# A change to a kernel

A Trainium2 kernel in Tile. Each change is traced through the code before it is run; then its result is given, and at the end why.

## The inputs

From the reference program:

~~~python
D_MODEL = 1024
BATCH = 1
SEQ = 256
DEPTH = 2
CHUNK = 64
GLA_HEADS = 4
GLA_DK = 64
GLA_DV = 128
GLA_RANK = 16
GLA_TAU = 16.0
RET_HEADS = 4
RET_DK = 128
RET_DV = 128
ROPE_BASE = 10000.0
D_FF = 2816
N_EXPERTS = 8
TOP_K = 2
D_FF_EXPERT = 1408
EPS = 1e-6
GLA_QK = GLA_HEADS * GLA_DK
GLA_V = GLA_HEADS * GLA_DV
RET_QK = RET_HEADS * RET_DK
RET_V = RET_HEADS * RET_DV
MIX_WIDTH = GLA_V + RET_V
IN_SPLITS = (GLA_QK, GLA_QK, GLA_V, GLA_V, GLA_RANK, RET_QK, RET_QK, RET_V, RET_V)
IN_WIDTH = sum(IN_SPLITS)
N_DENSE = (DEPTH + 1) // 2
N_MOE = DEPTH // 2
F32 = jnp.float32
GRID_W = 64
CTX_LEN = 256
N_MIXERS = 2
N_A = (DEPTH + 1) // 2
N_B = DEPTH // 2
N_MOD = 9
CONV_DIM = D_MODEL
CONV_W = 3
MLA_HEADS = 8
QK_NOPE = 128
QK_ROPE = 64
QK_HEAD = QK_NOPE + QK_ROPE
V_HEAD = 128
Q_LORA = 256
KV_LORA = 128
QK_SCALE = QK_HEAD ** -0.5
Q_BLOCK = 128
_drawn_inputs = setup_inputs
def setup_inputs(seed=0):
    out = dict(first_inputs(seed))
    for name, value in second_inputs(seed + 1).items():
        if name != "x":
            out[name + "_2"] = value
    return out
def setup_inputs(seed=0):
    import zlib
    import numpy as np
    out = dict(_drawn_inputs(seed))
    spreads = {}
    factors = {'norm_mix_g': 3.217,
     'norm_ffn_g': 2.972,
     'gla_b_alpha': 4.737,
     'gla_norm_g': 8.0,
     'ret_gn_g': 4.397,
     'ret_gn_b': 4.259,
     'ctx_2': 4.111,
     'mla_g_qa_2': 8.0,
     'mla_g_kva_2': 6.75,
     'mla_g_q_2': 8.0,
     'mla_g_k_2': 8.0}
    for name, (base, spread) in spreads.items():
        noise = np.random.default_rng([zlib.crc32(name.encode()), seed]).standard_normal(out[name].shape)
        drawn = base * np.exp(spread * noise) if base else spread * noise
        out[name] = __import__('jax').numpy.asarray(drawn.astype(out[name].dtype))
    for name, factor in factors.items():
        out[name] = (out[name] * factor).astype(out[name].dtype)
    return out
~~~

## The kernel

This version passes the check below. Parts that the changes do not touch are left out, as marked.

~~~python
from contextlib import ExitStack
import numpy as np
import concourse.bass as bass
import concourse.tile as tile
from concourse import mybir
from concourse._compat import with_exitstack
F32 = mybir.dt.float32
F32R = mybir.dt.float32r
I32 = mybir.dt.int32
AF = mybir.ActivationFunctionType
OP = mybir.AluOpType
AX = mybir.AxisListType
D = 1024
KD = 8
TOK = 256
# ... lines 16 to 25 left out
VECS = [("norm_mix_g", 16), ("norm_ffn_g", 16), ("final_g", 8), ("gla_norm_g", 8), ("ret_gn_g", 8), ("ret_gn_b", 8),
        ("g_norm_2", 48), ("sc_conv_2", 24), ("mla_g_qa_2", 2), ("mla_g_kva_2", 1), ("mla_g_q_2", 2), ("mla_g_k_2", 2),
        ("b_mod_2_0", 72), ("ada_b", 96), ("b_mod_2_1", 72), ("c", 8)]
NV = sum(n for _, n in VECS)
class Stream:
    def __init__(self, nc, raw, split, nraw, nsplit):
        self.nc, self.raw, self.split = nc, raw, split
        self.nraw, self.nsplit = nraw, nsplit
        self.units, self.steps, self.deferred, self.behind, self.lows = [], [], [], [], []
    def step(self, units, fn, late=False, after=0, keep=False):
        self.steps.append((len(self.units), len(units), fn, late, keep))
        self.units += units
# ... lines 38 to 46 stand in the diff
    def run(self):
        nc, U = self.nc, self.units
        order = [i for i, u in enumerate(U) if u[1]]
        rank = {u: r for r, u in enumerate(order)}
        raws, parts = {}, {}
        st = dict(load=0, prep=0, early=0, used=0)
        freed = [False] * len(U)
        seq, held = [], []
        for i, u in enumerate(U):
            if self.behind[i]:
                held.append([i, self.behind[i]])
                continue
            seq.append(i)
# ... lines 60 to 64 left out
        def loads():
            while st["load"] < len(U):
# ... lines 67 to 71 left out
                a, b = src.shape[1], src.shape[2]
                t = self.raw.tile([128, 2048], F32, name="raw")
                v = t[:, :a * b].rearrange("p (a b) -> p a b", a=a)
# ... lines 75 to 81 stand in the diff
                assert st["load"] > before
            v = raws.pop(i)
            a, b = v.shape[1], v.shape[2]
            layout = U[i][2] if len(U[i]) > 2 else None
            if layout is not None:
                b = layout[0]
            hi = self.split.tile([128, 2048], F32R, name="whi")
# ... lines 89 to 95 stand in the diff
                    self.lows.append(lambda ld=ld, sv=sv, hd=hd: nc.vector.tensor_sub(ld, sv, hd.bitcast(F32)))
                else:
                    nc.vector.tensor_sub(ld, sv, hd.bitcast(F32))
            parts[i] = (h, l)
            if split_later:
# ... lines 101 to 114 stand in the diff
            st["early"] = n
            st["used"] += n
# ... lines 117 to 123 stand in the diff
            loads()
            need = [i for i in range(a, a + n) if U[i][1]]
            if need:
                preps(rank[need[-1]] + 1)
                if not late:
                    preps(len(order))
            got = []
            for i in range(a, a + n):
                if U[i][1]:
                    got.append(parts.pop(i))
                else:
                    assert i in raws
                    got.append(raws.pop(i))
# ... lines 137 to 147 left out
            if late and late != "none":
                preps(len(order))
# ... lines 150 to 155 left out
class Weight:
    def __init__(self, a, ap, units):
        self.a, self.ap, self.units = a, ap, units
    def __getitem__(self, i):
        return Weight(self.a[i], self.ap, self.units)
    def unit(self, k0, k1, c0, c1):
# ... lines 162 to 164 left out
def kmajor(w, k0, k1, c0, c1):
    if isinstance(w, Weight):
        return w.unit(k0, k1, c0, c1)
    return w[k0 * 128:k1 * 128, c0:c1].rearrange("(k p) n -> p k n", p=128)
@with_exitstack
def body(ctx: ExitStack, tc: tile.TileContext, A: dict, out: bass.AP):
# ... lines 171 to 173 left out
    cst = ctx.enter_context(tc.tile_pool(name="cst", bufs=1))
    rawp = ctx.enter_context(tc.tile_pool(name="rawp", bufs=5))
    splp = ctx.enter_context(tc.tile_pool(name="splp", bufs=3))
    tmp = ctx.enter_context(tc.tile_pool(name="tmp", bufs=5))
    ctx.enter_context(tc.manual_schedule())
    S = Stream(nc, rawp, splp, 5, 3)
    mm = nc.tensor.matmul
    def bank():
        return ps_a.tile([128, 512], F32, name="acc")
    def tbank():
        return ps_t.tile([128, 512], F32, name="tb")
    def T():
        return tmp.tile([128, 512], F32, name="T")
    ident = cst.tile([128, 128], F32, name="ident")
# ... lines 188 to 206 left out
    VT = cst.tile([128, NV], F32, name="vec")
    nc.scalar.dma_start(VT, A["vecs"])
    def vc(name, i, n=1):
        return VT[:, col[name] + i:col[name] + i + n]
    nc.scalar.activation(conds[0], conds[0], AF.Silu)
    def second_conds():
        for t, name in zip(conds, ("c_2", "c_ctx_2")):
            nc.gpsimd.dma_start(t, A[name].to_broadcast([128, D]))
            nc.scalar.activation(t, t, AF.Silu)
    MOD = {}
    queue = []
    def getmod(*key):
        return MOD[key]
    def column(w, cond, bias, out, last=True):
        nc.vector.tensor_tensor_reduce(w if last else T().bitcast(mybir.dt.bfloat16), w, cond, 1.0, bias, OP.mult,
                                       OP.add, out)
    def mod_steps(key, unit, bias, nvec):
        state = {}
        def mk(u):
            def fn(raw):
                if u == 0:
                    state["m"] = cst.tile([128, nvec, KD], F32, name="mod" + "_".join(map(str, key)))
                for j in range(2):
                    m = 2 * u + j
                    for i in range(nvec):
                        column(raw[:, j], conds[i], vc(bias[0], bias[1] + m), state["m"][:, i, m:m + 1],
                               i == nvec - 1)
                if u == 3:
                    MOD[key] = state["m"]
# ... lines 236 to 252 stand in the diff
            while queue[0][1] is None:
                S.step([], queue.pop(0)[2])
            key, src, fn = queue.pop(0)
            S.step([(src, False)], fn, after=2)
    def need(key):
        while any(q[0] == key for q in queue):
            fill(1)
    def warm(n):
# ... lines 261 to 269 stand in the diff
    def rate(r):
        pace["rate"], pace["due"] = r, 0.0
    def do(fn):
        S.step([], fn)
    H = [cst.tile([128, KD, TOK], F32, name=f"H{i}") for i in range(2)]
    def rsqrt_ops(ms, n):
        y = tmp.tile([128, 32], F32, name="rs", bufs=2)[:, :n]
# ... lines 277 to 302 left out
    def bcast(dst, cols):
        for i, c in enumerate(cols):
            nc.tensor.transpose(dst[:, i * 128:(i + 1) * 128], c, ident)
    class Stat:
        def __init__(self, off):
            self.off = off
            self.s = slice(off, off + TOK)
            self.H = H[off // TOK]
            self.pend = self.R = None
# ... lines 312 to 324 left out
        def mm(self):
            self.p = tbank()
            self.sums(self.p, 0, [accs[:, self.s], self.pend])
        def sums(self, p, b0, src):
            src = [x for x in src if x is not None]
            for j, t_ in enumerate(src):
                for t in range(2):
                    mm(p[:, blk(b0 + t)], t_[:, blk(t)], ones, start=(j == 0 and t == 0 and b0 == 0),
                       stop=(j == len(src) - 1), skip_group_check=True)
# ... lines 334 to 338 left out
        def rs(self):
            for op in self.rs_ops():
                op()
        def spread(self):
            self.R = tbank()
            bcast(self.R, [self.r[:, t:t + 1].to_broadcast([128, 128]) for t in range(2)])
# ... lines 345 to 364 left out
    class Final(Stat):
        def __init__(self):
            super().__init__(0)
            self.acc2 = cst.tile([128, TOK], F32, name="acc2")
            self.sq, self.n = [], 0
# ... lines 370 to 374 left out
        def take(self):
            if self.n == 0 and self.sq:
                self.p = tbank()
            for i, sq in enumerate(self.sq):
                for t in range(2):
                    mm(self.p[:, blk(i % 2 * 2 + t)], sq[:, blk(t)], ones, start=(self.n == 0), stop=True,
                       skip_group_check=True)
                    self.n += 1
            self.sq = []
        def mm(self):
            self.take()
        def rs(self):
            v = self.p.rearrange("p (t c) -> p t c", c=128)[:, :, 0]
            ms = tmp.tile([128, 32], F32, name="ms", bufs=2)
            nc.vector.tensor_scalar(ms[:, 0:2], v[:, 0:2], 1.0 / D, EPS, op0=OP.mult, op1=OP.add)
            nc.vector.tensor_scalar(ms[:, 2:4], v[:, 2:4], 1.0 / D, None, op0=OP.mult)
            nc.vector.scalar_tensor_tensor(ms[:, 2:4], ms[:, 0:2], EPS, ms[:, 2:4], op0=OP.mult, op1=OP.add)
            self.r = rsqrt(ms[:, 0:4], 4)
        def spread(self):
            self.R = tbank()
            bcast(self.R, [self.r[:, i:i + 1].to_broadcast([128, 128]) for i in (2, 3, 0, 1)])
            nc.scalar.copy(self.acc2, self.R[:, TOK:])
# ... lines 397 to 413 left out
        mm(o, whi, xhi, start=first, stop=False, skip_group_check=True)
        mm(o, whi, xlo, start=False, stop=False, skip_group_check=True)
        mm(o, wlo, xhi, start=False, stop=last, skip_group_check=True)
    def dot_x(o, xhi, xlo, whi, wlo, first, last):
        mm(o, xhi, whi, start=first, stop=False, skip_group_check=True)
        mm(o, xhi, wlo, start=False, stop=False, skip_group_check=True)
        mm(o, xlo, whi, start=False, stop=last, skip_group_check=True)
# ... lines 421 to 427 left out
    def out_proj(st, w, nk, T_, resid, k0=0, split=False, hook=None, between=None, kouter=False, late=False):
        kg = [(max(k, 0), k + 4) for k in range(-(-nk % 4), nk, 4)]
        holds = [{}, {}]
        order = [(cg, gi) for gi in range(len(kg)) for cg in range(2)] if kouter else \
            [(cg, gi) for cg in range(2) for gi in range(len(kg))]
        if True:
            for cg, gi in order:
# ... lines 435 to 471 left out
                act([kmajor(w, k0 + ka, k0 + kb, cg * 512, cg * 512 + 512)], fn,
                    late=late if cg == 1 and gi == len(kg) - 1 else False, quiet=kouter or cg == 1 and (split or gi == len(kg) - 1))
                if between is not None and cg == 0 and gi == 0:
                    do(between)
    def swiglu(st, T_, nff, w1, w3, w2, resid, entry, gp, hook=None):
# ... lines 477 to 494 left out
                    def fn(p1, p3, n=n):
                        st["g"] = gp()
                        nh_ = T_ // TOK
                        B = [[bank() for _ in range(2)] for _ in range(nh_)]
                        def mm_half(h, kcs):
                            for kc in kcs:
                                for i, (whi, wlo) in enumerate((p1, p3)):
                                    for j in range(n):
                                        dot_w(B[h][i][:, half(j)], whi[:, kc, blk(j)], wlo[:, kc, blk(j)],
                                              st["a"][0][:, kc, half(h)], st["a"][1][:, kc, half(h)],
                                              first=(kc == 0 and j == 0), last=(kc == KD - 1))
                        entry(mm_half, lambda h: evac(B[h][0], B[h][1], 0, n, h * TOK, TOK))
# ... lines 507 to 540 left out
    def entry_of(st, stats, ab, units=2):
# ... lines 542 to 605 left out
    def mixer(l, s_in, ab, resid):
        w = A["w_in"][l]
        st, m = {}, {}
        P = {}
# ... lines 610 to 643 left out
        units = [kmajor(w, 0, KD, 1536, 1664), kmajor(w, 0, KD, 0, 256)]
        if l == 0:
# ... lines 646 to 658 left out
            def row_step(k, then=None):
                def fn(raw):
                    if k == 0:
                        xs["b"] = bank()
                    for j in range(4):
                        mm(xs["b"][32 * j:32 * j + 32, :], xs["c"][:, k, :], raw[:, 0, j * 512:(j + 1) * 512],
                           start=(k == 0), stop=(k == KD - 1), skip_group_check=True)
                    if then is not None:
                        then()
                S.step([(A["modt"][k].rearrange("p (o n) -> p o n", o=1), False)], fn)
            def keep(pa, pq):
                xs["w"] = pa, pq
            def go():
                row = T()
                nc.scalar.copy(row, xs["b"])
                p = tbank()
                for q_ in range(4):
                    nc.tensor.transpose(p[:, blk(q_)], row[:, blk(q_)], ident)
                nc.vector.tensor_add(mod.rearrange("p (j q) -> p j q", j=4),
                                     p.rearrange("p (q j i) -> p i j q", q=4, j=4)[:, 0],
                                     vc("ada_b", 0, 2 * KD).rearrange("p (j q) -> p j q", j=4))
                nc.vector.scalar_tensor_tensor(A_, A_, 1.0, vc("norm_mix_g", 0, KD), op0=OP.add, op1=OP.mult)
                for k in range(KD + 1):
                    if k < KD:
                        t = xs["t", k] = T()[:, :TOK]
                        nc.vector.tensor_scalar(t, xs["v", k], A_[:, k:k + 1], mod[:, k:k + 1], op0=OP.mult, op1=OP.add)
                        nc.scalar.copy(st["a"][0][:, k], t)
# ... lines 686 to 688 left out
                S.free(2)
                S.ahead(2)
                first_out()
            do(condition)
            for k in range(KD):
                row_step(k, {0: first_stats, 2: normed}.get(k))
                if k == 4:
                    S.step([(u, True, None) for u in units], keep, late="none", keep=True)
            do(go)
        else:
            def first(pa, pq):
# ... lines 700 to 706 stand in the diff
                    for k in range(KD):
# ... lines 708 to 715 stand in the diff
                    whi, wlo = part
                    if u == 0:
                        hold[0], hold[1] = bank(), bank()
                    for b in range(2):
                        for k in range(4):
                            kc = 4 * u + k
                            dot_x(hold[b], st["a"][0][:, kc, blk(b)], st["a"][1][:, kc, blk(b)], whi[:, k], wlo[:, k],
                                  first=(kc == 0), last=(kc == KD - 1))
# ... lines 724 to 733 stand in the diff
                mm(z[:, b * 256:(b + 1) * 256], m["ga"][0:17, blk(b)], m["wal"][0:17, :],
                   start=(b == 0), stop=True, skip_group_check=True)
            e = T()
            nc.scalar.activation(e, z, AF.Abs)
            nc.scalar.activation(e, e, AF.Exp, scale=-1.0)
            nc.scalar.activation(e, e, AF.Ln, bias=1.0)
            m["la"] = P["p"].tile([128, 512], F32, name="la")
            nc.vector.scalar_tensor_tensor(m["la"], z, 0.0, e, op0=OP.min, op1=OP.subtract)
        def b_piece():
            b = bank()
            first = True
            for t in range(2):
                for p in range(2):
                    mm(b[:, p * 256 + t * 128:p * 256 + t * 128 + 128],
                       m["la"][:, t * 256 + p * 128:t * 256 + p * 128 + 128], m["K"][:, 0:128],
                       start=first, stop=True, skip_group_check=True)
                    first = False
            mt = lambda name: P["p"].tile([128, 512], F32, name=name)
            nc.sync.dma_start(m["dec"], A["consts"][:, C_DEC:C_DEC + 1536].rearrange("p (h c) -> p h c", h=4))
            bs = T()
            nc.scalar.copy(bs, b)
            m["eb"] = mt("eb")
            enb, ed = T(), T()
# ... lines 757 to 764 left out
            m["kd"] = T()
# ... lines 766 to 773 left out
        def score_piece():
            m["S"] = P["p"].tile([128, 1536], F32, name="S")[:, 0:1024].rearrange("p (h t) -> p h t", h=2)
# ... lines 776 to 855 left out
            def fn(b, o):
                x = o.rearrange("p (h c) -> p h c", h=4)
                x1, x2 = x[:, :, 0:64], x[:, :, 64:128]
                c = trig[:, 0, b][:, None, :].to_broadcast([128, 4, 64])
                s = trig[:, 1, b][:, None, :].to_broadcast([128, 4, 64])
                ta, tb = T(), T()
                va = ta.rearrange("p (u h c) -> p u h c", u=2, h=4)
                vb = tb.rearrange("p (u h c) -> p u h c", u=2, h=4)
                nc.vector.tensor_mul(va[:, 0], x1, c)
                nc.vector.tensor_mul(va[:, 1], x2, c)
                nc.vector.tensor_mul(vb[:, 0], x2, s)
                nc.vector.tensor_mul(vb[:, 1], x1, s)
                tag = f"rq{b}" if name == "rq" else "qk"[b]
                r = P["p"].tile([128, 512], F32, name=tag).rearrange("p (h u c) -> p h u c", h=4, u=2)
                nc.gpsimd.tensor_sub(r[:, :, 0], va[:, 0], vb[:, 0])
                nc.gpsimd.tensor_add(r[:, :, 1], va[:, 1], vb[:, 1])
                m[name, b] = r.rearrange("p h u c -> p h (u c)")
            return fn
        def rot_tr(name, scale):
            def fn():
                m[name] = P["p"].tile([128, 4, 256], F32, name=f"{name}T")
                for b in range(2):
                    t = tbank()
                    for h in range(4):
                        nc.tensor.transpose(t[:, blk(h)], m[name, b][:, h], ident)
                    nc.scalar.activation(m[name][:, :, blk(b)], t.rearrange("p (h t) -> p h t", h=4), AF.Copy, scale=scale)
            return fn
        def ret_scores():
            m["sd"] = P["p"].tile([128, 1536], F32, name="S").rearrange("p (h t) -> p h t", h=4)
            for h in range(4):
                bk = bank()
                mm(bk[:, 0:256], m["rk"][:, h, 0:128], m["rq"][:, h, :], start=True, stop=True, skip_group_check=True)
                mm(bk[:, 256:384], m["rk"][:, h, 128:256], m["rq"][:, h, 128:256], start=False, stop=True,
                   skip_group_check=True)
                nc.vector.tensor_mul(m["sd"][:, h], bk[:, :384], m["dec"][:, h])
        def ret_o():
            m["or"] = P["p"].tile([128, 2, 512], F32, name="or")
            for i in range(2):
                o = bank()
                for j in range(2):
                    h = 2 * i + j
                    mm(o[:, half(j)], m["rv", 0][:, blk(h)], m["sd"][:, h, 0:256], start=(j == 0), stop=False,
                       skip_group_check=True)
                    mm(o[:, j * 256 + 128:(j + 1) * 256], m["rv", 1][:, blk(h)], m["sd"][:, h, 256:384], start=False,
                       stop=True, skip_group_check=True)
                nc.scalar.copy(m["or"][:, i], o)
        def r_center():
            for i in range(2):
                mu = bank()
# ... lines 905 to 909 left out
        def r_norm2():
            for i in range(2):
                R = tbank()
                bcast(R, [m["rrs"][:, i * 4 + t:i * 4 + t + 1].to_broadcast([128, 128]) for t in range(4)])
                t = T()
                nc.vector.tensor_mul(t, m["or"][:, i], R)
                for j in range(2):
                    h = 2 * i + j
                    v = t[:, half(j)]
                    nc.scalar.activation(v, v, AF.Identity, scale=vc("ret_gn_g", 4 * l + h), bias=vc("ret_gn_b", 4 * l + h))
                    nc.vector.tensor_mul(v, v, gated("srg", h))
                    split_to(st["g"][0][:, 4 + h], st["g"][1][:, 4 + h], v)
        def silu_to(dst, i):
            def fn(o):
                m[dst, i] = P["p"].tile([128, 512], F32, name={"sg0": "sg0", "sg2": "qf", "srg0": "kb", "srg2": "rq0"}[f"{dst}{i}"])
                nc.scalar.activation(m[dst, i], o, AF.Silu)
            return fn
        def gated(dst, hd):
            return m[dst, hd // 2 * 2][:, half(hd % 2)]
        def rv_out(b, o):
# ... lines 930 to 942 stand in the diff
        do(rot_tr("rq", 128.0 ** -0.5))
# ... lines 944 to 957 stand in the diff
        do(close_pool)
    def moe(s_in, s_out, ab, resid):
        st, m = {}, {}
        P = {}
        W1, W3, W2 = A["moe_w1"][0], A["moe_w3"][0], A["moe_w2"][0]
        U1, U3, U2 = A["u_moe_w1"][0], A["u_moe_w3"][0], A["u_moe_w2"][0]
        def begin():
            p = P["p"] = open_pool("moe")
            m["hn"] = [p.tile([128, 2, D], F32R, name=f"hn{i}") for i in range(2)]
            m["ig"] = p.tile([128, 2, 136], F32, name="ig")
            m["K"] = const(p, C_LT, C_P)
            m["slot"] = p.tile([128, 2, NE], F32, name="slot")
            q = P["q"] = open_pool("moe_a")
# ... lines 971 to 990 stand in the diff
            for k in range(KD):
                dot_w(lg[:, 0:256], m["rp"][0][:, k], m["rp"][1][:, k], st["a"][0][:, k], st["a"][1][:, k],
                      first=(k == 0), last=(k == KD - 1))
            m["lt"] = T()[0:NE, 0:256]
            nc.scalar.copy(m["lt"], lg[0:NE, 0:256])
# ... lines 996 to 1001 stand in the diff
                for j in range(4):
                    nc.tensor.transpose(t[:, blk(j)], st["a"][i][:, 4 * g + j, blk(b)].bitcast(F32), ident)
                (nc.vector.tensor_copy if g and (i or b) else nc.scalar.copy)(m["hn"][i][:, b, g * 512:(g + 1) * 512], t)
        def choose():
            p = tbank()
            for b in range(2):
                nc.tensor.transpose(p[:, b * NE:(b + 1) * NE], m["lt"][:, blk(b)], ident[0:NE, 0:NE])
# ... lines 1009 to 1012 left out
            big = T()[:, 0:128].rearrange("p (b e f) -> p b e f", b=2, e=NE)
            eq = T()[:, 0:128].rearrange("p (b e f) -> p b e f", b=2, e=NE)
# ... lines 1015 to 1019 left out
            nc.vector.tensor_mul(eq, eq, ltm)
            nc.vector.tensor_add(big, big, eq)
# ... lines 1022 to 1027 stand in the diff
            sel = m["sel"]
            ls = m["K"][:, C_LS - C_LT:C_LS - C_LT + 128]
            parts = [[(ls, 0)], [(ones, 0), (ls, 1)], [(ones, 0), (ones, 1)]]
            for i, terms in enumerate(parts):
                for j, (a, b) in enumerate(terms):
                    mm(p[:, i * NE:(i + 1) * NE], a, sel[:, b], start=(i == 0), stop=(j == len(terms) - 1),
                       skip_group_check=True)
# ... lines 1035 to 1046 left out
            for b in range(2):
                nc.scalar.activation(e[:, b], L[:, b], AF.Exp, bias=sm[:, b:b + 1])
# ... lines 1049 to 1055 left out
        def rest():
            n = nc.values_load(m["mi"][0:1, 0:1], min_val=0, max_val=TOK)
            with tc.If(n > 128):
                with tc.tile_pool(name="rest", bufs=1) as r:
                    over = r.tile([128, 2, NE], F32, name="over")
                    nc.vector.scalar_tensor_tensor(over, m["slot"], 127.5, m["ig"][:, :, 128:136], op0=OP.is_gt, op1=OP.mult)
                    for e in range(NE):
                        gb = r.tile([128, TOK], F32, name="gb")
                        p = tbank()
                        bcast(p, [over[:, b, e:e + 1].to_broadcast([128, 128]) for b in range(2)])
                        nc.scalar.copy(gb, p[:, 0:TOK])
                        ob = [bank() for _ in range(4)]
                        for f in range(11):
                            parts = []
                            for i, src in enumerate((kmajor(W1[e], 0, KD, f * 128, f * 128 + 128),
                                                     kmajor(W3[e], 0, KD, f * 128, f * 128 + 128),
                                                     W2[e][f * 128:(f + 1) * 128, :].rearrange("p (k n) -> p k n", n=128))):
                                raw = r.tile([128, KD, 128], F32, name="raw")
                                nc.gpsimd.dma_start(raw, src)
                                hi = r.tile([128, KD, 128], F32R, name=f"hi{i}")
                                lo = r.tile([128, KD, 128], F32R, name=f"lo{i}")
                                split_to(hi, lo, raw)
                                parts.append((hi, lo))
                            hb = tbank()
# ... lines 1080 to 1084 left out
                            nc.scalar.activation(s, hb[:, half(0)], AF.Silu)
# ... lines 1086 to 1088 left out
                            split_to(gh, gl, s)
                            for c in range(KD):
                                dot_w(ob[c // 2][:, half(c % 2)], parts[2][0][:, c], parts[2][1][:, c], gh, gl,
# ... lines 1092 to 1098 stand in the diff
            io = m["K"][:, C_IO - C_LT:C_IO - C_LT + 128][:, None, None, :].to_broadcast([128, 2, 2, 128])
            nc.vector.tensor_tensor(oh, io, m["slot"][:, :, 2 * p:2 * p + 2][:, :, :, None].to_broadcast([128, 2, 2, 128]),
                                    op=OP.is_equal)
# ... lines 1102 to 1104 left out
        def back(p):
            m["oht", p] = P["p"].tile([128, 2, TOK], F32R, name="oht", bufs=2)
            m["gs", p] = P["p"].tile([128, 2], F32, name="gs", bufs=2)
            for i in range(2):
                t = tbank()
                tv = t[:, 0:272].rearrange("p (b c) -> p b c", b=2)
                for b in range(2):
                    mm(tv[:, b], m["oh"][:, b, i].bitcast(F32), m["ig"][:, b], start=(b == 0), stop=True,
                       skip_group_check=True)
                nc.scalar.copy(m["oht", p][:, i].rearrange("p (b c) -> p b c", b=2), tv[:, :, 0:128])
                e = 2 * p + i
                nc.vector.tensor_reduce(m["gs", p][:, i:i + 1], tv[:, :, 128 + e], axis=AX.X, op=OP.add)
        def gather(p, i, c2):
            o = bank()
            for q in range(2):
                for b in range(2):
                    mm(o[:, half(q)], m["hn"][i][:, b, blk(2 * c2 + q)], m["oh"][:, b].rearrange("p e s -> p (e s)"),
                       start=(q == 0 and b == 0), stop=(b == 1), skip_group_check=True)
            for j in range(2):
                (nc.vector.tensor_copy if c2 % 2 and p else nc.scalar.copy)(
                    m["xg", 2 * p + j][i][:, 2 * c2:2 * c2 + 2], o.rearrange("p (q e s) -> p q e s", q=2, e=2)[:, :, j])
        def scatter(p, c2, then=None):
            o = bank()
# ... lines 1128 to 1149 left out
        def at(e, u, fn):
            plan.setdefault((e, u), []).append(fn)
        def turn(c, n, v, e):
            def fn():
                t = tbank()
                for j in range(n):
                    nc.tensor.transpose(t[:, blk(j)], v[:, blk(j)], ident)
                hi, lo = m["g", e]
                tv = t[:, :n * 128].rearrange("p (k s) -> p k s", k=n)
                split_to(hi[:, c:c + n], lo[:, c:c + n], tv)
# ... lines 1160 to 1175 left out
                        def fn(part, e=e, p=p, i=i, cg=cg, n=n, nm=nm, u=u, hold=hold, idx=cg * 4 + (nm == 3) * 2 + u):
                            whi, wlo = part
                            if idx == 0:
                                m["g", e] = [P["p"].tile([128, 11, 128], F32R, name=f"g{q}") for q in range(2)]
                            if u == 0:
                                hold[nm] = bank()
                            xh, xl = m["xg", e]
                            for k in range(4):
                                kc = 4 * u + k
                                dot_x(hold[nm][:, :n * 128], xh[:, kc], xl[:, kc], whi[:, k], wlo[:, k],
                                      first=(kc == 0), last=(kc == KD - 1))
                            for f in plan.pop((e, idx), []):
                                f()
                            if nm == 3 and u == 1:
                                s, v = T()[:, :n * 128], T()[:, :n * 128]
                                nc.scalar.activation(s, hold[1][:, :n * 128], AF.Silu)
                                nc.vector.tensor_mul(v, s, hold[3][:, :n * 128])
                                at(e, idx + 1, turn(4 * cg, n, v, e))
# ... lines 1194 to 1223 left out
    class Halves:
        def __init__(self, *parts):
            self.parts = list(parts)
# ... lines 1227 to 1234 left out
    def mla(ab, stats, resid):
        P = {}
        st, m = {}, {}
# ... lines 1238 to 1296 left out
        def normed():
            rs, p = m["rs"], P["b"]
# ... lines 1299 to 1328 left out
        def uq(part0, part1):
            parts = (part0, part1)
            pq = tbank()
            sums = None
            for h2 in range(4):
# ... lines 1334 to 1349 left out
                sums = (h2, pq, sn, stl)
# ... lines 1351 to 1371 left out
        def chain(dst, p, n):
            m[dst] = P["b"].tile([128, n, 8], F32, name=dst)
# ... lines 1374 to 1383 left out
        def ukv(part):
# ... lines 1385 to 1388 left out
            def ksums(h):
                for t in range(4):
                    mm(pk[:, blk(t)], ksq[h][:, blk(t)], m["win"][:, 0, 128 - h:256 - h], start=False, stop=(h == 7),
                       skip_group_check=True)
            for h in range(8):
# ... lines 1394 to 1396 left out
                if h == 0:
                    qsums(*m["sums"])
                    chain("qrs", m["sums"][1], 2)
                    for t in range(4):
                        mm(pk[:, blk(t)], m["kr2"][0:64, blk(t)], ones[0:64, :], start=(t == 0), stop=False,
                           skip_group_check=True)
# ... lines 1403 to 1443 left out
        def qfin(h2):
            rs = m["qrs"]
# ... lines 1446 to 1455 left out
        def kfin(h2):
            rs = m["krs"]
# ... lines 1458 to 1492 left out
        def attend(h, pt):
            if h == 4:
                st["g"][0].parts.append(P["b"].tile([128, 4, TOK], F32R, name="qn0"))
# ... lines 1496 to 1534 left out
    def conv(stats, ab, resid, hook):
        P = {}
        st, m = {}, {}
# ... lines 1538 to 1547 left out
        for m2 in range(4):
# ... lines 1549 to 1579 left out
            def unit(nm, m2=m2):
                c0 = {"b": 0, "c": D, "u": 2 * D}[nm] + m2 * 256
                return kmajor(w, 0, KD, c0, c0 + 256)
            if m2 == 0:
                def fn(pc_, pu, alloc=alloc, products=products, out_c=out_c, out_u=out_u):
                    alloc("c")
                    alloc("u")
                    def mm_half(h, kcs):
                        for kc in kcs:
                            products("c", pc_, half(h), [kc])
                            products("u", pu, half(h), [kc])
                    entry_of(st, stats, ab)(mm_half)
                    out_c()
                    out_u()
# ... lines 1594 to 1612 left out
    def ffn(name, stats, ab, w1, w3, w2, resid, hook=None):
        P = {}
        st = {}
# ... lines 1616 to 1625 left out
        if T_ > TOK:
            do(stats[0].spread)
# ... lines 1628 to 1632 left out
    def taker(s):
        def hook():
            s.mm()
            s.rs()
        return hook
    nc.sync.dma_start(H[0], A["xt"])
    s_a = Stat(0)
    def first_stats():
        s_a.p = tbank()
        for k in range(KD):
            sq = T()[:, :TOK]
            nc.scalar.activation(sq, H[0][:, k], AF.Square)
            for t in range(2):
                mm(s_a.p[:, blk(t)], sq[:, blk(t)], ones, start=(k == 0 and t == 0), stop=(k == KD - 1),
                   skip_group_check=True)
        s_a.rs()
        s_a.spread()
    stat = s_a
    s_c = Stat(TOK)
    def squares(a, b):
# ... lines 1653 to 1655 left out
            s_c.flush()
        else:
            S.later(1, lambda: squares(b, min(b + 3, KD)))
# ... lines 1659 to 1665 stand in the diff
        def ab_of(which, l=l, cols=cols):
            def fn():
                if which not in cols:
                    g = vc("norm_mix_g" if which == 0 else "norm_ffn_g", 8 * l, 8)
                    cols[which] = [(scale_cols(f"1{l}{which}", g, getmod(1, l, 3 * which + 1)[:, 0]),
                                    getmod(1, l, 3 * which)[:, 0])]
# ... lines 1672 to 1678 stand in the diff
        for v in (2, 3, 4):
            need((1, l, v))
        r2 = resid_of(lambda l=l: [getmod(1, l, 5)[:, 0]], [s_n])
        if l == 0:
            rate(0.88)
# ... lines 1684 to 1691 stand in the diff
    do(stat.mm)
    do(stat.rs)
    stats = [stat, s_c]
    for l in range(2):
        cols = {}
        def ab_of2(which, n=2, l=l, cols=cols):
            def fn():
                if which not in cols:
                    cols[which] = [(scale_cols(f"2{l}{which}{i}", vc("g_norm_2", 24 * l + 8 * which, 8),
                                               getmod(2, l, 3 * which + 1)[:, i]), getmod(2, l, 3 * which)[:, i])
                                   for i in range(n)]
                return cols[which]
            return fn
        def gate_of(which, n=2, l=l, cols=cols):
            def fn():
                k = ("g", which)
                if k not in cols:
                    g = getmod(2, l, 3 * which + 2)
                    cols[k] = [g[:, i] if which == 1 else half_cols(f"2{l}{which}{i}", g[:, i]) for i in range(n)]
                return cols[k]
            return fn
        for v in range(2):
            need((2, l, v))
        new = [Stat(0), Stat(TOK)]
        rate(0.45 if l == 0 else 0.8)
        ffn(f"ffn_b{l}", stats, ab_of2(0), A["ffn_w1_2"][l, 0], A["ffn_w3_2"][l, 0], A["ffn_w2_2"][l, 0],
            resid_of(gate_of(0), new), taker(new[0]))
        stats = new
        if l == 0:
            rate(0.8)
            for v in (2, 3, 4):
                need((2, l, v))
# ... lines 1724 to 1749 left out
def _constants():
# ... lines 1751 to 1765 left out
    e = np.arange(8)
    c[:, C_LT:C_LT + 64] = (e[None, :] < e[:, None]).astype(np.float32).reshape(-1)
    t = np.arange(256)
    inv = np.power(10000.0, (-(np.arange(16, dtype=np.float32) / np.float32(16))).astype(np.float64)).astype(np.float32)
    rows = (t // 64).astype(np.float32)
    cols = (t % 64).astype(np.float32)
    ang = np.stack([rows[None, :] * inv[:, None], cols[None, :] * inv[:, None]]).astype(np.float64)
    cos = np.repeat(np.cos(ang)[:, None], 2, axis=1).reshape(64, 256)
    sin = np.repeat(np.sin(ang)[:, None], 2, axis=1).reshape(64, 256)
    c[:, C_ROPE:C_ROPE + 256] = np.tile(cos, (2, 1))
    c[:, C_ROPE + 256:C_ROPE + 512] = np.tile(sin, (2, 1))
    lg = np.log(1.0 - 2.0 ** (-5.0 - np.arange(4)))
    s = t[:, None]
    d = t[None, :]
    for h in range(4):
        m = np.where(s // 64 == d // 64, np.exp(lg[h] * np.abs(d - s)), np.where(s // 64 < d // 64,
                     np.exp(lg[h] * np.abs(d - s)), 0.0))
# ... lines 1783 to 1786 left out
def _vectors(inputs):
    v = np.zeros((NV, 128), np.float32)
    r = 0
    for name, n in VECS:
        if name.startswith("b_mod_2_"):
            a = np.asarray(inputs["b_mod_2"])[int(name[-1])]
        else:
            a = np.asarray(inputs[name]).reshape(-1)
        if name in ("mla_g_q_2", "mla_g_k_2"):
            a = np.concatenate([a, a[128:192]])
        v[r:r + n] = a.reshape(n, 128)
        r += n
# ... lines 1799 to 1814 stand in the diff
    nc = _bacc.Bacc("TRN2", target_bir_lowering=False, num_devices=1)
# ... lines 1816 to 1821 stand in the diff
    for name, a in named:
        arrays[f"in_{name}_dram"] = a
        aps[name] = nc.dram_tensor(f"in_{name}_dram", a.shape, mybir.dt.from_np(a.dtype), kind="ExternalInput").ap()
    out = nc.dram_tensor("out_0_dram", (128, KD, TOK), F32, kind="ExternalOutput").ap()
    units = []
    wts = nc.dram_tensor("in_wts_dram", (N_UNITS, 128, 2048), F32, kind="ExternalInput").ap()
    for name in _UNITS:
        aps[name] = Weight(np.asarray(inputs[name]), wts, units)
    for name in ("moe_w1", "moe_w3", "moe_w2"):
        aps["u_" + name] = Weight(np.asarray(inputs[name]), wts, units)
    with tile.TileContext(nc) as tc:
        body(tc, aps, out)
    packed = np.zeros((N_UNITS, 128, 2048), np.float32)
    assert len(units) == N_UNITS, len(units)
    for i, u in enumerate(units):
# ... lines 1837 to 1839 left out
    return np.ascontiguousarray(r.results[0]["out_0_dram"].transpose(2, 1, 0)).reshape(1, TOK, D)
~~~

## The check

Each version is built for the chip and then run in the instruction-level simulator with its race detector on. The run must end, and the outputs must be finite and agree with the reference within bounds. A version can fail by a data race, a semaphore race, a deadlock, NaN or inf, wrong values, a read of memory that it has not written, or a refusal by the build. The simulator fills memory that was never written with NaN and refuses most reads of bytes that still belong to an earlier tile. Tile gives a tile its slot at its first write; tiles of one tag take their slots in the order in which the code first writes them, while other ready work may be reordered; a deadlock over slots is found when the kernel is built.

## Change 1, to the kernel above

~~~diff
--- before.py
+++ after.py
@@ -38,9 +38,10 @@
         self.behind += [after] * len(units)
     def later(self, n, fn):
         self.deferred.append([n, fn])
-    def low(self):
-        while self.lows:
+    def low(self, n=None):
+        while self.lows and n != 0:
             self.lows.pop(0)()
+            n = None if n is None else n - 1
     def settle(self):
         while self.deferred:
             self.deferred.pop(0)[1]()
@@ -75,7 +76,7 @@
                 nc.sync.dma_start(v, src)
                 raws[i] = v
                 st["load"] += 1
-        def prep(i, split_later=False):
+        def prep(i, split_later=False, pieces=0):
             while i not in raws:
                 before = st["load"]
                 loads()
@@ -89,7 +90,15 @@
             lo = self.split.tile([128, 2048], F32R, name="wlo")
             h = hi[:, :a * b].rearrange("p (a b) -> p a b", a=a)
             l = lo[:, :a * b].rearrange("p (a b) -> p a b", a=a)
-            for pick in (layout[1] if layout is not None else [None]):
+            if pieces:
+                for j in range(pieces):
+                    q = slice(j * a // pieces, (j + 1) * a // pieces)
+                    def piece(q=q):
+                        nc.scalar.copy(h[:, q], v[:, q])
+                        nc.vector.tensor_sub(l[:, q], v[:, q], h[:, q].bitcast(F32))
+                    self.lows.append(piece)
+                split_later = True
+            for pick in (layout[1] if layout is not None else [None]) if not pieces else ():
                 hd, ld, sv = (h, l, v) if pick is None else (pick[0](h), pick[0](l), pick[1](v))
                 nc.scalar.copy(hd, sv)
                 if split_later:
@@ -101,14 +110,14 @@
                 self.lows.append(lambda: freed.__setitem__(i, True))
             else:
                 freed[i] = True
-        def preps(limit, split_later=False):
+        def preps(limit, split_later=False, pieces=0):
             while st["prep"] < len(order) and st["prep"] < st["used"] + self.nsplit and st["prep"] < limit:
                 i = order[st["prep"]]
                 if i not in raws:
                     loads()
                     if i not in raws:
                         return
-                prep(i, split_later)
+                prep(i, split_later, pieces)
                 st["prep"] += 1
                 loads()
         def done(n):
@@ -117,7 +126,8 @@
         def free(n):
             st["used"] += n
         self.done, self.free = done, free
-        self.ahead = lambda n=len(order), split_later=False: preps(min(len(order), st["prep"] + n), split_later)
+        self.ahead = lambda n=len(order), split_later=False, pieces=0: preps(min(len(order), st["prep"] + n),
+                                                                             split_later, pieces)
         for a, n, fn, late, keep in self.steps:
             if n:
                 self.low()
@@ -236,17 +246,41 @@
             return fn
         for u in range(4):
             queue.append((key, A["modt"][unit + u].rearrange("p (a b) -> p a b", a=2), mk(u)))
-    unit = 8
+    unit = 16
     for blk_ in (1, 2):
         nv = 6 if blk_ == 1 else 9
         for l in range(2):
-            for v in range(2 if blk_ == 1 and l == 0 else 0, nv):
+            for v in range(2 if l == 0 else 0, nv):
                 name = "ada_b" if blk_ == 1 else f"b_mod_2_{l}"
                 off = (48 * l if blk_ == 1 else 0) + 8 * v
                 mod_steps((blk_, l, v), unit, (name, off), 1 if blk_ == 1 or (l == 1 and v >= 5) else 2)
                 unit += 4
         if blk_ == 1:
             queue.append(("conds", None, second_conds))
+    class Rows:
+        def __init__(self, cond, unit):
+            self.cond, self.unit = cond, unit
+        def step(self, k, then=None, after=0):
+            def fn(raw):
+                if k == 0:
+                    self.b = bank()
+                for j in range(4):
+                    mm(self.b[32 * j:32 * j + 32, :], self.cond()[:, k, :], raw[:, 0, j * 512:(j + 1) * 512],
+                       start=(k == 0), stop=(k == KD - 1), skip_group_check=True)
+                if then is not None:
+                    then()
+            S.step([(A["modt"][self.unit + k].rearrange("p (o n) -> p o n", o=1), False)], fn, after=after)
+        def columns(self, dst, bias, n):
+            row = T()
+            nc.scalar.copy(row, self.b)
+            p = tbank()
+            for q in range(4):
+                nc.tensor.transpose(p[:, q * 128:(q + 1) * 128], row[:, q * 128:(q + 1) * 128], ident)
+            for i in range(n):
+                d = dst if n == 1 else dst[:, i]
+                nc.vector.tensor_add(d.rearrange("p (j q) -> p j q", j=4),
+                                     p.rearrange("p (q j i) -> p i j q", q=4, j=4)[:, i],
+                                     bias.rearrange("p (j q) -> p j q", j=4))
     pace = {"rate": 0.0, "due": 0.0}
     def fill(n):
         for _ in range(min(n, len(queue))):
@@ -261,9 +295,11 @@
         p = bank()
         for _ in range(n):
             mm(p[:, 0:128], ones, ones, start=True, stop=True, skip_group_check=True)
-    def act(units, fn, layout=None, late=False, quiet=False):
+    def act(units, fn, layout=None, late=False, quiet=False, mods=None):
         pace["due"] += pace["rate"]
-        if pace["due"] >= 1 and not quiet:
+        if mods is not None:
+            fill(mods)
+        elif pace["due"] >= 1 and not quiet:
             fill(1)
             pace["due"] -= 1
         S.step([(u, True, layout) for u in units], fn, late)
@@ -700,7 +736,7 @@
                 entry_of(st, [s_in], ab, 0)(lambda h, kcs: first_products(pa, pq, kcs))
                 first_out()
             act(units, first, late=True, quiet=True)
-        def stat_w(c0, fn_out, quiet=False):
+        def stat_w(c0, fn_out, n=0):
             def fn(part):
                 o = bank()
                 for j in range(2):
@@ -708,8 +744,8 @@
                         dot_w(o[:, half(j)], part[0][:, k, blk(j)], part[1][:, k, blk(j)],
                               st["a"][0][:, k], st["a"][1][:, k], first=(k == 0 and j == 0), last=(k == KD - 1))
                 fn_out(o)
-            act([kmajor(w, 0, KD, c0, c0 + 256)], fn, quiet=quiet)
-        def stat_x(c0, fn_out, *mid):
+            act([kmajor(w, 0, KD, c0, c0 + 256)], fn, mods=(1 - l) * n)
+        def stat_x(c0, fn_out, *mid, n=(0, 1)):
             hold = {}
             def mk(u):
                 def fn(part):
@@ -724,10 +760,10 @@
                         if u == 1:
                             fn_out(b, hold[b])
                 return fn
-            act([kmajor(w, 0, 4, c0, c0 + 512)], mk(0))
+            act([kmajor(w, 0, 4, c0, c0 + 512)], mk(0), mods=(1 - l) * n[0])
             if mid:
                 mid[0](mid[1])
-            act([kmajor(w, 4, 8, c0, c0 + 512)], mk(1))
+            act([kmajor(w, 4, 8, c0, c0 + 512)], mk(1), mods=(1 - l) * n[1])
         def z_piece():
             z = bank()
             for b in range(2):
@@ -930,13 +966,13 @@
             m["rv", b] = P["p"].tile([128, 512], F32, name=("kf", "qb")[b])
             nc.scalar.copy(m["rv", b], o)
         do(z_piece)
-        stat_w(256, lambda o: nc.scalar.copy(m["k"], o))
+        stat_w(256, lambda o: nc.scalar.copy(m["k"], o), 1)
         if l == 0:
             do(angles)
         do(b_piece)
         stat_x(1552, rot_out("rq"))
         do(kd_piece)
-        stat_x(512, lambda b, o: nc.scalar.copy(m["gv"][:, b], o))
+        stat_x(512, lambda b, o: nc.scalar.copy(m["gv"][:, b], o), n=(0, 2))
         do(score_piece)
         stat_x(2064, rot_out("rk"))
         do(state_piece)
@@ -944,14 +980,14 @@
         stat_w(1024, silu_to("sg", 0))
         do(go_piece)
         do(rot_tr("rk", 1.0))
-        stat_x(2576, rv_out, do, ret_scores)
+        stat_x(2576, rv_out, do, ret_scores, n=(2, 1))
         do(g_norm1)
-        stat_w(1280, silu_to("sg", 2))
+        stat_w(1280, silu_to("sg", 2), 2)
         do(ret_o)
-        stat_w(3088, silu_to("srg", 0))
+        stat_w(3088, silu_to("srg", 0), 2)
         do(r_center)
         do(g_norm2)
-        stat_w(3344, silu_to("srg", 2), True)
+        stat_w(3344, silu_to("srg", 2))
         do(r_norm1)
         need((1, l, 2))
         out_proj(st, A["w_out"][l], KD, TOK, resid, between=r_norm2, kouter=True, late="none" if l == 1 else False)
@@ -971,20 +1007,30 @@
             st["a"] = a_tiles(q, TOK)
             rw = q.tile([128, KD, NE], F32, name="rw")
             nc.gpsimd.dma_start(rw, A["router_w"][0].rearrange("(k p) e -> p k e", p=128))
-            warm(8)
-            s_in.mm()
-            s_in.rs()
-            warm(8)
+            m["c"] = q.tile([128, KD, 32], F32, name="c")
+            nc.gpsimd.memset(m["c"], 0.0)
+            cc = T()[:, 0:2 * KD].rearrange("p (i k) -> p i k", i=2)
+            nc.gpsimd.dma_start(cc, A["ccol"][:, 1:3])
+            nc.scalar.activation(m["c"][:, :, 0:2].rearrange("p k i -> p i k"), cc, AF.Silu)
             rp = m["rp"] = [q.tile([128, KD, 128], F32R, name=f"rp{i}") for i in range(2)]
             for t in rp:
                 nc.gpsimd.memset(t.bitcast(F32), 0.0)
             nc.scalar.copy(rp[0][:, :, 0:NE], rw)
             nc.vector.tensor_sub(rp[1][:, :, 0:NE], rw, rp[0][:, :, 0:NE].bitcast(F32))
-            S.ahead(2, True)
         do(begin)
+        rows = Rows(lambda: m["c"], KD)
+        def row_steps(a, b):
+            for k in range(a, b):
+                rows.step(k)
+        def sums():
+            s_in.mm()
+            s_in.rs()
+        row_steps(0, 2)
+        do(sums)
+        row_steps(2, 4)
+        do(s_in.spread)
+        row_steps(4, 6)
         def logits():
-            s_in.spread()
-            warm(10)
             for _ in s_in.modulate(st["a"][0], st["a"][1], *ab()[0]):
                 pass
             lg = bank()
@@ -996,6 +1042,7 @@
             for b in range(2):
                 nc.scalar.copy(m["ig"][:, b, 0:128], ident)
         do(logits)
+        row_steps(6, 8)
         def tokens(i, b):
             for g in range(2):
                 t = bank()
@@ -1022,6 +1069,10 @@
             sel = m["sel"] = q.tile([128, 2, NE], F32, name="sel")
             nc.vector.tensor_reduce(sel, big, axis=AX.X, op=OP.add)
             nc.vector.tensor_scalar(sel, sel, 1.5, None, op0=OP.is_lt)
+            t = cst.tile([128, 2, 2 * KD], F32, name="mod2_0_0")
+            rows.columns(t, vc("b_mod_2_0", 0, 2 * KD), 2)
+            for v in range(2):
+                MOD[2, 0, v] = t[:, :, v * KD:(v + 1) * KD]
         do(choose)
         def slots():
             p = tbank()
@@ -1092,7 +1143,8 @@
                                       first=(f == 0 and c % 2 == 0), last=(f == 10))
                         for c in range(KD):
                             resid(c, ob[c // 2][:, half(c % 2)], 0, False)
-        do(lambda: warm(24))
+        do(lambda: S.ahead(2, True))
+        do(lambda: warm(36))
         do(rest)
         def lists(p):
             oh = P["p"].tile([128, 2, 2, 128], F32R, name="oh")
@@ -1659,7 +1711,7 @@
     def context():
         nc.sync.dma_start(H[1], A["ctxt"])
         S.later(6, lambda: squares(0, 2))
-    at = [i for i, q in enumerate(queue) if q[0] == (2, 0, 0)][0]
+    at = [i for i, q in enumerate(queue) if q[0] == (2, 0, 2)][0]
     queue[at:at] = [("ctx", None, context)]
     for l in range(2):
         cols = {}
@@ -1672,7 +1724,7 @@
                 return cols[which]
             return fn
         s_f, s_n = Stat(0), (Stat(0) if l == 0 else Final())
-        rate(1.0 if l == 0 else 0.67)
+        rate(0.0)
         for v in range(2):
             need((1, l, v))
         mixer(l, stat, ab_of(0), resid_of(lambda l=l: [getmod(1, l, 2)[:, 0]], [s_f]))
@@ -1684,8 +1736,6 @@
             ffn("ffn_a", [s_f], ab_of(1), A["ffn_w1"][0], A["ffn_w3"][0], A["ffn_w2"][0], r2)
         else:
             need((1, 1, 5))
-            for v in range(2):
-                need((2, 0, v))
             rate(0.0)
             moe(s_f, s_n, ab_of(1), r2)
         stat = s_n
@@ -1799,16 +1849,19 @@
     return np.ascontiguousarray(v.T)
 def _transposed(t):
     return np.ascontiguousarray(np.asarray(t)[0].reshape(TOK, KD, 128).transpose(2, 1, 0))
+def _conditions(inputs):
+    return np.ascontiguousarray(np.stack([np.asarray(inputs[n]).reshape(KD, 128) for n in ("c", "c_2", "c_ctx_2")])
+                                .transpose(2, 0, 1))
 def _modulations(inputs):
-    u = []
+    u, rows = [], []
     for name in ("ada_w", "w_mod_2"):
         for l, w in enumerate(np.asarray(inputs[name])):
             t = w.T
-            if name == "ada_w" and l == 0:
-                u.append(w[:, :2 * D].reshape(KD, 128, 2 * D))
+            if l == 0:
+                rows.append(w[:, :2 * D].reshape(KD, 128, 2 * D))
                 t = t[2 * D:]
             u.append(t.reshape(-1, 2, 128, D).transpose(0, 2, 1, 3).reshape(-1, 128, 2 * D))
-    return np.concatenate(u)
+    return np.concatenate(rows + u)
 def kernel(**inputs):
     import concourse.bacc as _bacc
     from concourse.bass_utils import run_bass_kernel_spmd as _run
@@ -1816,6 +1869,7 @@
     arrays, aps = {}, {}
     named = [(n, np.ascontiguousarray(inputs[n])) for n in _INS] + [("consts", _constants()), ("vecs", _vectors(inputs)),
                                                                     ("modt", _modulations(inputs)),
+                                                                    ("ccol", _conditions(inputs)),
                                                                     ("xt", _transposed(inputs["x"])),
                                                                     ("ctxt", _transposed(inputs["ctx_2"])),
                                                                     ("c_ctx_2", np.asarray(inputs["c_ctx_2"]).reshape(1, D))]
~~~

### Trace

1. Hunks in order.
   - `low(n)`: bounded draining of `self.lows`.
   - `prep`/`preps`/`ahead`: a `pieces` argument, default 0.
   - Modulation queue: `unit = 16`, and `l == 0` starts at v=2 for both blocks.
   - New `Rows` class: one `acc` bank, four PSUM quadrants, one `T`, one `tb`.
   - `act(mods=)`: an explicit fill count that replaces the pace.
   - `stat_w`/`stat_x`: pass `(1 - l) * n`.
   - Mixer calls: the `n` values.
   - moe: `c` tile in pool `q`, row steps, `columns` in `choose`, `S.ahead` and `warm` moved.
   - Main: the `at` key, `rate(0.0)`, and removal of `need((2, 0, v))` before moe.
   - Host: `_conditions`, `_modulations`, `ccol`.

2. `low()`: with n=None, `n != 0` is true and n stays None, so it drains as before. No printed call passes `pieces`, so `if pieces:` is false and the `for` keeps its old list. These hunks change nothing that runs.

3. Do the packed units match the indices? `rows` holds 8 units of `ada_w[0]` and 8 of `w_mod_2[0]`, so indices 0..15. Then `u` holds (6144-2048)/256 = 16, then 24, then (9216-2048)/256 = 28, then 36. The loop starts at 16 with four units per v: 4 v's, 6, 7, 9 give 16, 24, 28, 36. Layer 0's `row_step` still reads `modt[k]`; `Rows(..., KD)` reads 8..15. They agree.

4. Is `Rows` arithmetically right? For k=0, j=0..3 each matmul writes partitions 32j..32j+31 with `start`. The Trainium skill's PSUM page limits that clear to the bank and the quadrants written, so the four groups are independent. k=3 accumulates and k=7 stops. After the transposes, `p[:, q*128 + 32*j + i]` holds output column j*512 + q*128 + p, chunk 4j+q; `(q j i) -> i j q` and `(j q)` on the bias and destination agree. `t[:, :, 0:8]` is v=0 and 8:16 is v=1, with the same [128, 2, 8] shape `getmod` gave before. The add has one PSUM input.

5. Who writes `m["c"]`? A GpSimd memset, then Silu into columns 0:2 from `cc`, loaded from `ccol[:, 1:3]` = c_2, c_ctx_2, in the order of `conds`. Columns 2..31 are zero. `ccol` is in `named` with shape (128, 3, 8). The row steps come after `do(begin)`, so all of it is written first.

6. Banks: `rows.b` stays open from the first row step to `choose`; `lg` is another `acc` tile there, and the helper `tokens` takes `acc` tiles too. `s_in.p` is read by `rs`, then `R` is opened and read in `logits`; each is one `tb`. The pool depths are left out; no cycle is visible. `S.ahead(2, True)` after the slots work is a later prefetch; steps with units call `self.low()` first.

7. What did the removed `need((2, 0, v))` carry? `fill` contains `while queue[0][1] is None: S.step([], queue.pop(0)[2])`, so the `conds` and `ctx` entries run only when a unit behind them is filled. Formerly `ctx` sat before (2,0,0), and mixer 1's paced fills at 0.67 stepped both. Now it sits before (2,0,2). Question: what forces it before `ffn_b0`, which uses `stats = [stat, s_c]` and both halves `H[0]`, `H[1]`?

8. Count the fills. Block 1 holds 16 + 24 = 40 units. Mixer 0: 1 (256), 1 (1552), 2 (512), 1 (2064), 3 (2576), 2 (1280), 2 (3088), in all 12. `need` for v=2..4 is then met. `ffn_a` at `rate(0.88)`: act calls for the w1/w3 column pairs and 12 for w2, at most one fill each; over left-out lines, a guess of roughly 20. On that guess the total is near 32, short of 40. For l=1 `rate(0.0)` holds and `mods=(1 - l) * n` is 0, so `fill(0)`. The needs up to `need((1, 1, 5))` pop any remainder one at a time and stop when no (1,1,5) is left. The queue head is then `conds`, `ctx`, (2,0,2).

9. Then `rate(0.0)` and `moe(...)`: `act` adds 0 to `due`, so it fills nothing. Lines 1160-1175 and 1194-1223 of moe are left out; no printed moe line calls `fill` or `need`. After moe come `do(stat.mm)`, `do(stat.rs)`, and for l=0 `need((2, l, v))` with v in 0, 1. Those keys are no longer in the queue (`MOD` gets them from `choose`), so `any(...)` is False and nothing is filled.

10. `rate(0.45)` resets `due` to 0, then `ffn("ffn_b0", ...)`. First act: due 0.45, no fill; second 0.90, none; third 1.35, so `fill(1)` first steps `second_conds` and `context`. Four fills by the ninth act also fit (2,0,2) being ready for the first `out_proj`, which suggests moe does no filling of its own.

11. The first act of `ffn_b0` is the entry: `st["g"] = gp()` and `entry(mm_half, ...)` with `entry_of(st, stats, ab)` over both stats. It modulates `H[1]` and uses `s_c`'s sums. `H[1]` is written by `nc.sync.dma_start(H[1], A["ctxt"])` only inside `context`; the s_c half is accumulated by `squares`, deferred six steps further still. Both come after the entry in the order the code writes. No earlier printed write of `H[1]` exists, and Tile orders accesses by that order, so the read does not wait for the later DMA.

12. Could `ffn`'s left-out lines 1616-1632 fill first? They are unseen; the printed ones show only `do(stats[0].spread)`. The `need` calls for `ffn_b0` are all printed and empty.

13. Weighing: steps 2 to 6 close on their lines. Steps 7 to 11 leave the context tokens unloaded when the first unit of `ffn_b0` reads them, on every schedule. The forecast is a read of never-written memory: `H[1]` and the s_c sums. A build-time exception for a missing s_c statistic is the nearest alternative, and hidden fills in moe the way to a pass.

Verdict before the run: it reads memory that it has not written, or goes out of bounds (chance of passing: 24 in 100).

### Result

The version read memory that it had not written, or went out of bounds.

~~~text
RuntimeError: Attempt to read data for sbuf tensor accs_84 (id: 11) accessed memory that's uninitialized
~~~

## Trying a fix

Step 11 found this fault, from steps 7 and 9: `accs_84` is most likely `accs`, whose `s_c` half does not get its squares before the entry of `ffn_b0` reads it. It was set off by the loss of every fill that reached past `ctx` before the entry of `ffn_b0`. Anchoring `context` before `(1, 1, 5)` gets it stepped ahead of moe, since no (1, 1, 5) unit is left in the queue after `need((1, 1, 5))`.

~~~diff
--- before.py
+++ after.py
@@ -1712,5 +1712,5 @@
         nc.sync.dma_start(H[1], A["ctxt"])
         S.later(6, lambda: squares(0, 2))
-    at = [i for i, q in enumerate(queue) if q[0] == (2, 0, 2)][0]
+    at = [i for i, q in enumerate(queue) if q[0] == (1, 1, 5)][0]
     queue[at:at] = [("ctx", None, context)]
     for l in range(2):
~~~

`context` is now stepped ahead of the four `(1, 1, 5)` units, and the deferred squares run out before `logits` holds `m["lt"]`. Both `H[1]` and the `s_c` sums are then written before `ffn_b0`. `conds` stays ahead of `(2, 0, 2)`, its first user. The risk is in slots: squares take `T` tiles while `s_f` may still hold one, and `rows.b` keeps a bank open, with the PSUM pool depths left out. A pass is likelier. Chance of passing: 76 in 100.

The patched version passed the check.

The pass confirms that `context` and its deferred squares, stepped ahead of the four (1, 1, 5) units, write what `ffn_b0` reads; the patched version was not run on a chip. It cures the fault and takes back no other part of the change. That the squares end before `logits` rests on left-out lines of the step loop, and the pass does not show it. Stepping `context` in the `else` branch before `moe`, in place of the queue entry, would put it later, but still ahead of `ffn_b0`; that was not tried.

## Why change 1 failed

The deciding rule is in the code: `fill` runs an entry with no source only on the way to a unit behind it. Before the change mixer 1's paced fills at 0.67 reached units behind `ctx`, and so forced it out. Afterwards no request made before the entry of `ffn_b0` reached past it, and Tile has no earlier write to order the read after. A chip would be harmed: the statistic would be taken from whatever SBUF held.

The trace in hindsight. The forecast was right, by the real cause. Steps 7 to 11 decided it, and their conclusion holds. Step 8's "roughly 20" fills in `ffn_a` was an estimate over left-out lines; the count is 28, which with mixer 0's 12 makes just the 40, so no remainder is left for `need((1, 1, 5))`; only a count past 40 would have run `ctx`. Steps 9 and 12 rested on left-out lines of `moe` and `ffn`; the result settles that nothing hidden there wrote the sums in time. Step 6 left the PSUM pool depths open; the build finished, and the patched version passed with the same row steps and the same open bank.

To carry over. When a change removes a demand on a work queue or moves an entry in it, check what else that demand forced out: an entry that `fill` runs only on the way to a unit behind it must have such a unit still filled, or be stepped directly, before its data is read.
